# A change to a kernel

A Trainium2 kernel in raw Bass for eight cores. Each change is traced through the code before it is run; then its result is given, and at the end why.

## The inputs

From the reference program:

~~~python
D_MODEL = 1024
BATCH = 1
SEQ = 1024
DEPTH = 2
CHUNK = 64
N_META = 16
N_A = DEPTH // 2
N_B = DEPTH - N_A
A_DK = 128
A_DV = 128
A_HEADS = D_MODEL // A_DK
HGRN_BLOCK = 16
B_HD = 64
B_HEADS = D_MODEL // B_HD
B_KV_HEADS = 4
B_GROUP = B_HEADS // B_KV_HEADS
WINDOW = 128
WIN_CHUNKS = WINDOW // CHUNK
BAND = N_META + WIN_CHUNKS * CHUNK
T5_BUCKETS = 32
T5_MAX_DIST = 128
D_FF = ((8 * D_MODEL + 3 * 256 - 1) // (3 * 256)) * 256
ALPHA = (2.0 * DEPTH) ** 0.25
BETA = (8.0 * DEPTH) ** -0.25
LN_EPS = 1e-5
RMS_EPS = 1e-6
kernel_name = "yoco_hgrn2_swa_sink_deepnorm"
_drawn_inputs = setup_inputs
def setup_inputs(seed: int = 0) -> dict:
    key = jax.random.key(seed)
    ks = jax.random.split(key, 16)
    s = D_MODEL ** -0.5
    nrm = jax.random.normal
    return {
        "x": nrm(ks[0], (BATCH, SEQ, D_MODEL), jnp.float32),
        "meta_tokens": nrm(ks[1], (N_META, D_MODEL), jnp.float32),
        "w_in_a": nrm(ks[2], (N_A, D_MODEL, 4 * D_MODEL), jnp.float32) * s,
        "lb_logits": nrm(ks[3], (N_A, D_MODEL), jnp.float32),
        "gnorm_a": 1.0 + 0.1 * nrm(ks[4], (N_A, A_DV), jnp.float32),
        "w_out_a": nrm(ks[5], (N_A, D_MODEL, D_MODEL), jnp.float32) * s * BETA,
        "w_kv": nrm(ks[6], (D_MODEL, 2 * B_KV_HEADS * B_HD), jnp.float32) * s,
        "w_q_b": nrm(ks[7], (N_B, D_MODEL, B_HEADS * B_HD), jnp.float32) * s,
        "sinks_b": 0.5 * nrm(ks[8], (N_B, B_HEADS), jnp.float32),
        "w_out_b": nrm(ks[9], (N_B, D_MODEL, D_MODEL), jnp.float32) * s * BETA,
        "rel_bias": 0.5 * nrm(ks[10], (T5_BUCKETS, B_HEADS), jnp.float32),
        "w_ffn_in": nrm(ks[11], (DEPTH, D_MODEL, 2 * D_FF), jnp.float32) * s,
        "w_ffn_out": nrm(ks[12], (DEPTH, D_FF, D_MODEL), jnp.float32) * (D_FF ** -0.5) * BETA,
        "ln_gain": 1.0 + 0.1 * nrm(ks[13], (DEPTH, 2, D_MODEL), jnp.float32),
        "ln_bias": 0.02 * nrm(ks[14], (DEPTH, 2, D_MODEL), jnp.float32),
    }
def setup_inputs(seed=0):
    import zlib
    import numpy as np
    out = dict(_drawn_inputs(seed))
    spreads = {}
    factors = {'meta_tokens': 7.627, 'sinks_b': 91.942, 'rel_bias': 2.752}
    for name, (base, spread) in spreads.items():
        noise = np.random.default_rng([zlib.crc32(name.encode()), seed]).standard_normal(out[name].shape)
        drawn = base * np.exp(spread * noise) if base else spread * noise
        out[name] = __import__('jax').numpy.asarray(drawn.astype(out[name].dtype))
    for name, factor in factors.items():
        out[name] = (out[name] * factor).astype(out[name].dtype)
    return out
~~~

## The kernel

This version passes the check below. Parts that the changes do not touch are left out, as marked.

~~~python
import math
from contextlib import ExitStack
import concourse.bass as bass
import numpy as np
from concourse import mybir
F32 = mybir.dt.float32
F32R = mybir.dt.float32r
ACT = mybir.ActivationFunctionType
ALU = mybir.AluOpType
AX = mybir.AxisListType
CORES = 8
P = 128
D = 1024
# ... lines 14 to 20 left out
KEYS = OWN + SIDE
# ... lines 22 to 26 left out
FF = 2816
FW = 256
FG = FF // FW
HD = 64
BH = D // HD
BATCHES = BH // 4
# ... lines 33 to 39 left out
NL = len(LEVELS)
SIDE_LEVELS = 6
SEG = 256
LW = OWN // 2
# ... lines 44 to 50 stand in the diff
RAW_BIAS = 3
RAW_OUT = 2
RING = 6
EXTRA = 5
# ... lines 55 to 57 left out
HEAD_ORDER = [h for pair in PAIRS for h in pair]
# ... lines 59 to 72 left out
def level_constants():
# ... lines 74 to 76 left out
    for h in LEVELS:
        odd = np.arange(P)[np.arange(P) // h % 2 == 1][None, :]
        parts.append((s // h % 2 == 0) & (s // (2 * h) == odd // (2 * h)))
    return np.concatenate([x.astype(np.float32) for x in parts], axis=1)
C_IDENT, C_LATER, C_MASK = 0, P, 2 * P
CONST_W = 2 * P + NL * LW
F_TILES = [8, 7, 6, 0, 1, 5, 4, 3, 2]
I_TILES = [0, 1] + [2 + c for c in reversed(range(HIST))]
STEPS = [[(0, 0), (1, 0), (0, 1), (1, 1)], [(j, 0) for j in range(FG)]]
WIDE = list(range(2, FG))
# ... lines 87 to 89 left out
OUTS_AFTER = {j: [(j - 1, 0), (j - 1, 1)] for j in WIDE}
OUTS_AFTER[2] = [(1, 1)]
OUTS_AFTER[FG - 2] = [(FG - 3, 0)]
OUTS_AFTER[FG - 1] = [(FG - 2, 0), (FG - 1, 0), (FG - 3, 1), (FG - 2, 1), (FG - 1, 1)]
def product_blocks():
    blocks = []
    def panel(name, units, x=None):
        blocks.append((name, [(u, x) for u in units]))
# ... lines 98 to 107 left out
    def ffn(layer):
        steps = STEPS[layer]
        for s, (j, t) in enumerate(steps):
            panel(("in", layer, j, t), [("in", layer, j, k) for k in range(4)])
            if s > 0:
                jo, to = steps[s - 1]
# ... lines 114 to 133 left out
DONE = {}
for _n, (_name, _w, _x) in enumerate(PIECES):
    DONE[_name] = _n + 1
# ... lines 137 to 148 left out
WEIGHTS = [u for u in UNITS if u[0] != "x"]
WEIGHT_NO = {u: n for n, u in enumerate(WEIGHTS)}
# ... lines 151 to 153 left out
MIXER_DONE = DONE[("i", NG - 1, I_TILES[-1])]
def assign_places():
    free = [0] * RING + [MIXER_DONE] * EXTRA + [DONE[("oa", 1, 0, 0)]] * FFN_ONLY
    held, place, before, since = {}, {}, {}, {}
    for u in WEIGHTS:
        ffn_only = [max(f, DONE[("ob", 1, 1)]) if u[1] == 1 else f for f in free[RING + EXTRA:]]
# ... lines 160 to 172 left out
def raw_places():
    places, turn = [], []
    ends = [start for start, _ in RAW_STAGES[1:]] + [len(UNITS)]
    for (start, more), end in zip(RAW_STAGES, ends):
        oldest = (turn.index(places[-1]) + 1) % len(turn) if places else 0
        turn = [len(turn) + i for i in range(more)] + turn[oldest:] + turn[:oldest]
        places += [turn[i % len(turn)] for i in range(end - start)]
    return places
RAW_PLACE = raw_places()
RAW_TURN = [RAW_PLACE[:n + 1].count(RAW_PLACE[n]) for n in range(len(UNITS))]
def raw_before(n):
    earlier = [m for m in range(n) if RAW_PLACE[m] == RAW_PLACE[n]]
    return earlier[-1] if earlier else None
# ... lines 186 to 199 stand in the diff
    points = [("start", 0, None)]
    def after(name, most=None):
        points.append((name, DONE[name], most))
    for g in range(NG):
        for part, tiles in zip("qgfi", ([0, 1], [0, 1], F_TILES, I_TILES)):
            for t in tiles:
                after((part, g, t), 2 if (part, g, t) == ("i", NG - 1, I_TILES[-1]) or part == "f" and t == F_TILES[-1]
                      else None)
    after(("oa", 0, 0, 0), 4)
    after(("oa", 1, 0, 0), 3)
    after(("oa", 1, 1, 0), 1)
    for n, name in enumerate([("oa", 0, 0, 1), ("oa", 0, 0, 1), ("oa", 0, 1, 1), ("oa", 0, 1, 1)]):
        points.append((("rows", n), DONE[name], 1))
    after(("oa", 1, 1, 1), 4)
    def ffn(layer, after_turn, after_in):
        for s, (j, t) in enumerate(STEPS[layer]):
            if s > 0:
                points.append((("turn", layer, j, t), DONE[("in", layer, j, t)] - 2, after_turn))
# ... lines 218 to 231 stand in the diff
    after(("ob", 1, 1), 2)
    ffn(1, 3, 3)
    return points
SPLITS = {}
_n = 0
for _name, _reach, _most in split_points():
    SPLITS[_name] = []
    while _n < len(UNITS) and FREE_AT[UNITS[_n]] <= _reach and (_most is None or len(SPLITS[_name]) < _most):
        SPLITS[_name].append(UNITS[_n])
# ... lines 241 to 245 left out
def trunk(nc, A, out):
    ctx = ExitStack()
    with ctx:
        def sem(name):
            return ctx.enter_context(nc.semaphore(name))
# ... lines 251 to 257 left out
        with ExitStack() as st:
            YH, YL = ([sb(f"{x}0", [P, KT, OWN], F32R, st)] for x in ("YH", "YL"))
            YH.append(sb("YH1", [P, KT, SIDE], F32R, st))
            YL.append(sb("YL1", [P, KT, SIDE], F32R, st))
# ... lines 262 to 265 left out
        const = sb("const", [P, CONST_W])
        ident = const[:, C_IDENT:C_IDENT + P]
# ... lines 268 to 300 left out
            S = sb("S", [P, GW], F32, st)
# ... lines 302 to 305 left out
        with ExitStack() as st:
# ... lines 307 to 326 left out
            sinkB = sb("sinkB", [P, BH], F32, st)
            sm = sb("sm", [P, 2, 4, 4], F32, st)
            with ExitStack() as sa:
                QK = sb("QK", [P, D], F32, sa)
# ... lines 331 to 334 left out
                PR = [sb(f"PR{i}", [P, 4, 1 + KEYS], F32, sa) for i in range(2)]
# ... lines 336 to 340 left out
        bank = [ctx.enter_context(nc.psum_tensor(f"bank{i}", [P, 512], F32)) for i in range(8)]
        lb_dram = nc.dram_tensor("lb_scratch", [2, D], F32)
        bias_dram = nc.dram_tensor("bias_scratch", [BH, P, VEC_W], F32)
        raw_loaded = [sem(f"raw_loaded{i}") for i in range(RAW_FROM[-1])]
        hi_done, gemm = sem("hi_done"), sem("gemm")
        lo_done, lo_done_pool = sem("lo_done"), sem("lo_done_pool")
# ... lines 347 to 357 left out
        def stream(sp):
            for n, u in enumerate(UNITS):
# ... lines 360 to 363 left out
                elif place >= RAW_FROM[4]:
                    sp.wait_ge(gemm, DONE[("ob", 1, 1)])
                elif place >= RAW_FROM[3]:
                    sp.wait_ge(a_lg, BATCHES)
                elif place >= RAW_FROM[2]:
                    sp.wait_ge(gemm, DONE[("kv", 1)])
# ... lines 370 to 385 left out
        def split_hi(act, point):
            for u in SPLITS[point]:
                n = UNIT_NO[u]
                hi, _, _ = places(u)
                act.wait_ge(raw_loaded[RAW_PLACE[n]], 16 * RAW_TURN[n])
                if FREE_AT[u]:
                    act.wait_ge(gemm, FREE_AT[u])
                if PLACE.get(u, 0) >= RING and u not in BEFORE:
                    act.wait_ge(h_k, NG * HIST)
                    act.wait_ge(x_op, NG)
                    act.wait_ge(l_sc, 8 * NG)
                    if PLACE[u] >= RING + EXTRA:
                        act.wait_ge(o_ao, 2 * NG)
                nc.scalar.activation(hi, raw_of(u), ACT.Copy).then_inc(hi_done, 1)
        def split_lo(dve, point):
            for u in SPLITS[point]:
                n = UNIT_NO[u]
                hi, lo, _ = places(u)
                if not LO_POOL[n]:
                    dve.wait_ge(hi_done, n + 1)
                    nc.vector.tensor_tensor(lo, raw_of(u), hi.bitcast(F32), ALU.subtract)\
                        .then_inc(lo_done, 1)
        def split_pool(pool, point):
            for u in SPLITS[point]:
                n = UNIT_NO[u]
                hi, lo, _ = places(u)
                if LO_POOL[n]:
                    pool.wait_ge(hi_done, n + 1)
                    nc.gpsimd.tensor_tensor(lo, raw_of(u), hi.bitcast(F32), ALU.subtract)\
                        .then_inc(lo_done_pool, 1)
        def product(pe, name, xh, xl, rows, to, first=True, last=True, between=None):
            units = dict(BLOCKS)[name]
            for i, (w, x) in enumerate(units):
# ... lines 419 to 430 left out
                m.then_inc(gemm, 1)
                if between and i + 1 in between:
                    between[i + 1]()
        c_load, c_row, c_bias = sem("c_load"), sem("c_row"), sem("c_bias")
        c_ms, c_lb, c_lbs, c_lbB, c_vec, c_vec_s, c_vec_o = (
            sem(x) for x in ("c_ms", "c_lb", "c_lbs", "c_lbB", "c_vec", "c_vec_s", "c_vec_o"))
# ... lines 437 to 439 left out
        (qg_silu, gn_mul, q_tr, q_ev, f_sig, f_half, f_gate, f_tr, p_ln, k_ev, pads) = (
            sem(x) for x in ("qg_silu", "gn_mul", "q_tr", "q_ev", "f_sig", "f_half", "f_gate", "f_tr",
                             "p_ln", "k_ev", "pads"))
        (h_ln, h_car, h_hi, h_lo, h_tri, h_exp, h_k, v_ev, h_st, s_ev) = (
            sem(x) for x in ("h_ln", "h_car", "h_hi", "h_lo", "h_tri", "h_exp", "h_k", "v_ev", "h_st", "s_ev"))
        (l_odd, l_d, l_even, l_op, l_up, l_sc, l_mp, l_pm) = (
            sem(x) for x in ("l_odd", "l_d", "l_even", "l_op", "l_up", "l_sc", "l_mp", "l_pm"))
        (x_q, x_d, x_k, x_qs, x_op, x_mm, x_ev, o_mm, o_sq, o_chain, o_rs, o_ao, o_tr, y_hi, y_lo) = (
            sem(x) for x in ("x_q", "x_d", "x_k", "x_qs", "x_op", "x_mm", "x_ev", "o_mm", "o_sq", "o_chain", "o_rs",
# ... lines 449 to 530 left out
        def keep_clock(rows, cols, to, n):
            for _ in range(n):
                nc.tensor.matmul(to[:, 0:WARM_W], rows, cols, start=True, stop=True)
# ... lines 534 to 622 left out
        def state_scalar(act, g):
# ... lines 624 to 626 left out
            nc.scalar.activation(S[:, :], bank[2][:, :], ACT.Copy, scale=-1.0).then_inc(s_ev, 1)
# ... lines 628 to 634 left out
        def out_split_scalar(act, g, tiles=(0, 1)):
            for t in tiles:
# ... lines 637 to 639 left out
                nc.scalar.activation(YH[t][:, GROUP * g:GROUP * (g + 1), :], src, ACT.Copy).then_inc(y_hi, 1)
        def q_scalar(act, g):
            for t in range(2):
# ... lines 643 to 646 left out
                nc.scalar.activation(to, src, ACT.Copy, scale=float(P) ** -0.5).then_inc(q_ev, 1)
        def mixer_scalar(act):
            split_hi(act, "start")
            act.dma_start(const[:, :], A["const"]).then_inc(c_load, 16)
# ... lines 651 to 655 left out
            for g in range(NG):
                for k, (part, t) in enumerate([("q", 0), ("q", 1), ("g", 0), ("g", 1)]):
                    n = ROWS[t]
                    act.wait_ge(gemm, DONE[(part, g, t)])
# ... lines 660 to 673 left out
                for k, t in enumerate(F_TILES):
                    n = ROWS[t] if t < 2 else P
                    act.wait_ge(gemm, DONE[("f", g, t)])
# ... lines 677 to 706 left out
                def gate_high(k):
# ... lines 708 to 710 left out
                    nc.scalar.activation(LGH[:, :], LG[k % 2][:, :], ACT.Copy).then_inc(h_hi, 1)
# ... lines 712 to 716 left out
                for b, t in enumerate(I_TILES):
                    n = ROWS[t] if t < 2 else P
                    act.wait_ge(gemm, DONE[("i", g, t)])
# ... lines 720 to 729 left out
                    nc.scalar.activation(to, mix_bank("i", g, t), ACT.Copy).then_inc(v_ev, 1)
# ... lines 731 to 754 left out
                nc.scalar.activation(PX[:, :], bank[4][0:CHUNK, :], ACT.Copy).then_inc(x_ev, 1)
# ... lines 756 to 767 left out
        def level_vector(dve, g, i):
# ... lines 769 to 788 left out
            else:
                dve.wait_ge(l_even, g * (NL - 1) + i)
                nc.vector.tensor_tensor(Ee, Ee, Ke, ALU.mult).then_inc(l_op, 1)
# ... lines 792 to 829 left out
        def cross_vector(dve, g):
# ... lines 831 to 842 left out
            nc.vector.tensor_tensor(QS2[:, :, :], QS[:, :, 0:OWN], DP[:, :, :].broadcast_to([P, GROUP, OWN]),
                                    ALU.mult).then_inc(x_op, 1)
        def out_vector(dve, g, tiles=(0, 1)):
            for t in tiles:
# ... lines 847 to 851 left out
                nc.vector.tensor_scalar(ms, ss, 1.0 / P, RMS_EPS, ALU.mult, ALU.add).then_inc(o_chain, 1)
# ... lines 853 to 877 left out
        def lower_bound(dve):
# ... lines 879 to 883 left out
            nc.vector.tensor_tensor(lrow[:, 5, :], lrow[:, 3, :], lrow[:, 4, :], ALU.mult).then_inc(c_lb, 1)
# ... lines 885 to 887 left out
            nc.vector.tensor_scalar(lrow[:, 1, :], lrow[:, 0, :], -1.0, 1.0, ALU.mult, ALU.add).then_inc(c_lb, 1)
# ... lines 889 to 945 left out
        def mixer_gpsimd(pool):
# ... lines 947 to 957 left out
            for g in range(NG):
# ... lines 959 to 976 left out
                for k, t in enumerate(F_TILES):
# ... lines 978 to 980 left out
                    nc.gpsimd.tensor_tensor(f, f, omB[0:n, :], ALU.mult).then_inc(f_half, 1)
# ... lines 982 to 1032 left out
        n_chain = [[sem(f"n{i}_chain{t}") for t in range(2 if i < 2 else 1)] for i in range(4)]
        n_rs = [[sem(f"n{i}_rs{t}") for t in range(2 if i < 2 else 1)] for i in range(4)]
        n_y = [[sem(f"n{i}_y{t}") for t in range(2 if i < 2 else 1)] for i in range(4)]
        n_tr = [[sem(f"n{i}_tr{t}") for t in range(2 if i < 2 else 1)] for i in range(4)]
        n_hi = [[sem(f"n{i}_hi{t}") for t in range(2 if i < 2 else 1)] for i in range(4)]
        n_lo = [[sem(f"n{i}_lo{t}") for t in range(2 if i < 2 else 1)] for i in range(4)]
        r_load = sem("r_load")
        row_load = [sem(f"row_load{i}") for i in range(4)]
        def norm_half(dve, i, t, f):
            banks, ready = NORM_IN[i](t)
            n, c = ROWS[t], n_chain[i][t]
            r = R[t][0:n, 512 * f:512 * (f + 1)]
            dve.wait_ge(gemm, ready[f])
            nc.vector.scalar_tensor_tensor(out=r, in0=r, scalar=ALPHA, in1=bank[banks[f]][0:n, :],
                                           op0=ALU.mult, op1=ALU.add).then_inc(c, 1)
            dve.wait_ge(c, 2 * f + 1)
            nc.vector.bn_stats(stat[0:n, t, 6 * f:6 * f + 6], r).then_inc(c, 1)
        def norm_stats(dve, i, t, between=None, parts=(0, 1)):
# ... lines 1051 to 1060 left out
        def norm_rows(dve, i, t):
# ... lines 1062 to 1066 left out
            for f in range(2):
                nc.vector.scalar_tensor_tensor(out=r[:, half[f]], in0=r[:, half[f]], scalar=mean,
                                               in1=gainB[0:n, half[f]], op0=ALU.subtract, op1=ALU.mult)\
                    .then_inc(c, 1)
            dve.wait_ge(n_rs[i][t], 1)
            for f in range(2):
                dve.wait_ge(c, 7 + f)
                nc.vector.scalar_tensor_tensor(out=r[:, half[f]], in0=r[:, half[f]], scalar=rstd,
                                               in1=biasB[0:n, half[f]], op0=ALU.mult, op1=ALU.add)\
# ... lines 1076 to 1081 left out
        def norm_tensor(pe, i, t, banks, parts=(0, 1)):
            n = ROWS[t]
            for f in parts:
                pe.wait_ge(n_y[i][t], f + 1)
                for k in range(4):
                    m = nc.tensor.transpose(bank[banks[f]][:, k * P:k * P + n],
                                            R[t][0:n, (4 * f + k) * P:(4 * f + k + 1) * P], ident[0:n, 0:n])
                m.then_inc(n_tr[i][t], 1)
        def norm_scalar(act, i, t, banks):
            n = ROWS[t]
            for f in range(2):
# ... lines 1093 to 1101 stand in the diff
                                        ALU.subtract).then_inc(n_lo[i][t], 1)
        ACC = [[4, 5], [6, 7]]
        f_silu, f_hid, f_htr, f_hhi, f_hlo = (
            [sem(f"ffn{layer}_{x}") for layer in range(2)] for x in ("silu", "hid", "htr", "hhi", "hlo"))
        w_in, w_sg, w_su, w_silu, w_hid, w_hh, w_hl = (
            sem(x) for x in ("w_in", "w_sg", "w_su", "w_silu", "w_hid", "w_hh", "w_hl"))
        def hidden_free(act, j):
            last_out = {2: None, 3: (0, 1), 4: (1, 1)}.get(j, (j - RING_H, 1))
            if last_out:
                act.wait_ge(gemm, DONE[("out", 0, *last_out)])
        def wide_in(pe, j, between=None):
# ... lines 1113 to 1122 left out
            if n == 0:
                for w, _ in units:
                    wait_split(pe, UNIT_NO[w])
                for b, m in enumerate(M_ORDER):
                    between[b]()
                    for k in range(KT):
                        i = part(units[k // 2][0], k, m)
                        if b == 3 and k % 2 == 1:
                            i.then_inc(gemm, 1)
# ... lines 1132 to 1134 left out
            for q, (w, _) in enumerate(units):
                wait_split(pe, UNIT_NO[w])
                for b, m in enumerate(M_ORDER):
                    for k in (2 * q, 2 * q + 1):
                        i = part(w, k, m)
                    if b == 3:
                        i.then_inc(gemm, 1)
                    elif q == 3:
                        i.then_inc(w_in, 1)
        def wide_scalar(act, j):
# ... lines 1145 to 1148 left out
            for c in range(2):
# ... lines 1150 to 1152 left out
                nc.scalar.activation(HWH[j % RING_H][:, c, :], HB[c][:, 0:BOTH], ACT.Copy).then_inc(w_hh, 1)
        def wide_vector(dve, j):
# ... lines 1155 to 1158 left out
            def hidden(c):
                dve.wait_ge(w_silu, 2 * n + c + 1)
                dve.wait_ge(w_su, 2 * n + c + 1)
                nc.vector.tensor_tensor(HB[c][:, 0:BOTH], HB[c][:, 0:BOTH], G[c][:, 0:BOTH], ALU.mult).then_inc(w_hid, 1)
# ... lines 1163 to 1172 left out
            dve.wait_ge(gemm, DONE[("in", 0, j, "w")])
# ... lines 1174 to 1179 left out
        def ffn_tensor(pe, layer, norm):
            steps = STEPS[layer]
            def turn(s):
                n = ROWS[steps[s][1]]
                pe.wait_ge(f_hid[layer], s + 1)
                if s >= 2:
                    pe.wait_ge(f_hlo[layer], s - 1)
                for k in range(2):
                    m = nc.tensor.transpose(bank[2 + s % 2][:, k * P:k * P + n], HB[s % 2][0:n, k * P:(k + 1) * P],
                                            ident[0:n, 0:n])
                m.then_inc(f_htr[layer], 1)
            def out(s, between=None, wide=None):
                j, t = wide or steps[s]
                n = ROWS[t]
                if wide:
                    pe.wait_ge(w_hl, 2 * (j - 1))
                    hh, hl = (x[j % RING_H][:, :, OWN * t:OWN * t + n] for x in (HWH, HWL))
                else:
                    pe.wait_ge(f_hlo[layer], s + 1)
                    hh, hl = HH[s % 2], HL[s % 2]
                units = [("out", layer, j, k) for k in range(2)]
                order = [(k, f) for k in range(2) for f in range(2)]
                if j == FG - 1:
                    order = [(k, f) for f in range(2) for k in range(2)]
                for w in units:
                    wait_split(pe, UNIT_NO[w])
                for i, (k, f) in enumerate(order):
                    at = PLACE[units[k]]
                    sh, sl = hh[:, k, 0:n], hl[:, k, 0:n]
                    to = bank[ACC[t][f]][0:n, :]
                    wh, wl = WH[at][:, 512 * f:512 * (f + 1)], WL[at][:, 512 * f:512 * (f + 1)]
                    nc.tensor.matmul(to, sh, wh, start=j == 0 and k == 0, stop=False)
                    nc.tensor.matmul(to, sh, wl, start=False, stop=False)
                    m = nc.tensor.matmul(to, sl, wh, start=False, stop=j == FG - 1 and k == 1)
                    if i % 2 == 1:
                        m.then_inc(gemm, 1)
                    if between and i == 1:
                        between()
            def middle(s):
                if s > 0:
                    turn(s - 1)
                if steps[s][0] == 0:
                    pe.wait_ge(n_lo[norm][steps[s][1]], 2)
            for s, (j, t) in enumerate(steps):
                n = ROWS[t]
                if s == 0 and layer == 1:
                    norm_tensor(pe, norm, 0, ACC[0], [0])
                    keep_clock(ident, const[:, 0:WARM_W], bank[2], NORM_WARM[1])
                    norm_tensor(pe, norm, 0, ACC[0], [1])
                    keep_clock(ident, const[:, 0:WARM_W], bank[2], NORM_WARM[2])
# ... lines 1230 to 1233 left out
                product(pe, ("in", layer, j, t), XH[t], XL[t], n, bank[s % 2][0:n, :], between={2: lambda: middle(s)})
                if layer == 0 and s == 1:
                    norm_tensor(pe, norm, 1, ACC[1])
                if s > 0:
                    early = layer == 1 and s == len(steps) - 1
                    out(s - 1, (lambda: turn(s)) if early else None)
# ... lines 1240 to 1243 left out
            for j in WIDE:
                if j == 2:
                    wide_in(pe, j, [lambda: pe.wait_ge(f_hid[0], last), lambda: (turn(last), pe.wait_ge(f_hlo[0], last)),
                                    lambda: pe.wait_ge(f_hid[0], last + 1), lambda: pe.wait_ge(f_hlo[0], last + 1)])
                    out(last)
# ... lines 1249 to 1258 stand in the diff
                n = ROWS[steps[s][1]]
                act.wait_ge(f_htr[layer], s + 1)
                if s >= 2:
                    act.wait_ge(gemm, DONE[("out", layer, *steps[s - 2])])
                src = bank[2 + s % 2][:, 0:2 * P].rearrange("p (k c) -> p k c", c=P)[:, :, 0:n]
                nc.scalar.activation(HH[s % 2][:, :, 0:n], src, ACT.Copy).then_inc(f_hhi[layer], 1)
            for s, (j, t) in enumerate(steps):
                n = ROWS[t]
                if j == 0:
                    norm_scalar(act, norm, t, ACC[t])
                    if layer == 0 and t == 0:
                        split_hi(act, ("rows", 2))
                        split_hi(act, ("rows", 3))
                        split_hi(act, ("oa", 1, 1, 1))
                    if layer == 1:
                        split_hi(act, ("ob", 1, 1))
                if s > 0:
                    hidden(s - 1)
                    split_hi(act, ("turn", layer, j, t))
                act.wait_ge(gemm, DONE[("in", layer, j, t)])
# ... lines 1279 to 1281 left out
                split_hi(act, ("in", layer, j, t))
            hidden(len(steps) - 1)
            if layer == 0:
                for j in WIDE:
# ... lines 1286 to 1291 stand in the diff
            def hidden(s):
                n = ROWS[steps[s][1]]
                dve.wait_ge(f_hhi[layer], s + 1)
# ... lines 1295 to 1298 left out
            for s, (j, t) in enumerate(steps):
                n = ROWS[t]
                if j == 0:
                    if t == 0:
                        norm_stats(dve, norm, 0, between=(lambda: split_lo(dve, ("ob", 0, 1))) if layer == 1 else None,
                                   parts=(0, 1) if layer == 1 else (1,))
                        norm_rows(dve, norm, 0)
                        if layer == 0:
                            split_lo(dve, ("rows", 0))
                    norm_split_vector(dve, norm, t, ACC[t])
                    if t == 1:
                        split_lo(dve, ("in", 0, 0, 0))
                        split_lo(dve, ("in", 0, 1, 0))
                    if layer == 0 and t == 0:
                        split_lo(dve, ("rows", 1))
                        norm_stats(dve, norm, 1)
                        split_lo(dve, ("rows", 2))
                    if layer == 1:
                        split_lo(dve, ("norm", 2))
                if s > 0:
                    hidden(s - 1)
                if layer == 0 and s == 1:
                    split_lo(dve, ("oa", 1, 1, 1))
                if s > 0:
                    split_lo(dve, ("turn", layer, j, t))
# ... lines 1324 to 1326 left out
                nc.vector.tensor_tensor(HB[s % 2][0:n, :], bank[s % 2][0:n, FW:2 * FW], G[s % 2][0:n, :], ALU.mult)\
                    .then_inc(f_hid[layer], 1)
                if layer == 0 and s == 0:
                    split_lo(dve, ("rows", 3))
                    norm_rows(dve, norm, 1)
                if layer == 1 and s == 0:
                    split_lo(dve, ("ob", 1, 1))
                if layer == 1 or s > 1:
                    split_lo(dve, ("in", layer, j, t))
            hidden(last)
            if layer == 0:
                for j in WIDE:
                    wide_vector(dve, j)
                    split_lo(dve, ("wide", j))
                    if FG - 4 <= j < FG - 1:
# ... lines 1342 to 1348 stand in the diff
            lambda t: (OB, [DONE[("ob", f, 1)] for f in range(2)]),
            lambda t: (ACC[0], [DONE[("out", 1, FG - 1, 0)] - 1 + f for f in range(2)]),
        ]
        OB = [6, 7]
        (a_q, a_kv, a_qtr, a_ktr, a_qev, a_kev, a_sc, a_lg, a_mx, a_nm, a_e, a_rc, a_tr, a_tev0, a_tev1, a_o, a_on,
         a_otr, a_ohi, a_olo, a_bf, a_bfm, a_sk) = (
# ... lines 1355 to 1360 stand in the diff
                pe.wait_ge(a_q, f + 1)
                for k in range(4):
                    c = 4 * f + k
                    m = nc.tensor.transpose(bank[to][:, k * P:(k + 1) * P], QK[:, c * P:(c + 1) * P], ident)
                m.then_inc(a_qtr, 1)
            def k_turn(t, to):
                n = ROWS[t]
                pe.wait_ge(a_kv, t + 1)
                for k in range(2):
                    m = nc.tensor.transpose(bank[to][:, k * P:k * P + n], KK[t][0:n, k * P:(k + 1) * P],
                                            ident[0:n, 0:n])
                m.then_inc(a_ktr, 1)
            def scores(b):
                if b >= 2:
                    pe.wait_ge(a_lg, b - 1)
                for p in range(2):
                    c = 2 * b + p
                    for par in range(2):
                        r = slice(HD * par, HD * (par + 1))
                        m = nc.tensor.matmul(bank[SC[b % 2][par]][:, p * KEYS:(p + 1) * KEYS], QA[r, c, :],
                                             KA[r, c // 4, :], start=True, stop=True)
# ... lines 1382 to 1387 stand in the diff
                for x in range(4):
                    nc.tensor.transpose(bank[0][:, x * P:(x + 1) * P], PR[b % 2][:, x, 1:1 + OWN], ident)
                    m = nc.tensor.transpose(bank[1][0:SIDE, x * P:(x + 1) * P], PR[b % 2][:, x, 1 + OWN:], ident)
                m.then_inc(a_tr, 1)
            def values(b):
                pe.wait_ge(a_tev0, b + 1)
                pe.wait_ge(a_tev1, b + 1)
                if b >= 2:
                    pe.wait_ge(a_on, b - 1)
                for x in range(4):
                    kv = 2 * (b // 2) + x % 2
                    to = bank[2 + b % 2][:, x * HD:(x + 1) * HD]
                    nc.tensor.matmul(to, PT[0][:, x * P:(x + 1) * P], VV[0][:, kv * HD:(kv + 1) * HD],
                                     start=True, stop=False)
                    m = nc.tensor.matmul(to, PT[1][0:SIDE, x * P:(x + 1) * P],
                                         VV[1][0:SIDE, kv * HD:(kv + 1) * HD], start=False, stop=True)
                m.then_inc(a_o, 1)
            def out_turn(f):
                pe.wait_ge(a_on, 2 * f + 2)
                for k in range(4):
                    c = 4 * f + k
                    m = nc.tensor.transpose(bank[4 + f][:, k * P:(k + 1) * P], QK[:, c * P:(c + 1) * P], ident)
                m.then_inc(a_otr, 1)
            def out_b(hf, kh, between=None):
                ks = slice(4 * kh, 4 * kh + 4)
                product(pe, ("ob", hf, kh), YH[0][:, ks, :], YL[0][:, ks, :], P, bank[OB[hf]][:, :], kh == 0, kh == 1,
                        between)
            pe.wait_ge(n_lo[1][0], 1)
            product(pe, ("qb", 0), XH[0], XL[0], P, bank[0][:, :], between={2: lambda: pe.wait_ge(n_lo[1][0], 2)})
            product(pe, ("kv", 0), XH[0], XL[0], P, bank[2][:, :])
            norm_tensor(pe, 1, 1, ACC[1])
            q_turn(0, 4)
            k_turn(0, 5)
            pe.wait_ge(n_lo[1][1], 2)
            product(pe, ("kv", 1), XH[1], XL[1], SIDE, bank[3][0:SIDE, :])
            def first_scores():
# ... lines 1424 to 1444 stand in the diff
            out_b(0, 0)
            values(3)
            out_b(1, 0, {1: lambda: out_turn(1)})
            pe.wait_ge(a_olo, 2)
            for hf in range(2):
# ... lines 1450 to 1459 stand in the diff
                nc.scalar.activation(QA[:, 4 * f:4 * f + 4, :], src, ACT.Copy).then_inc(a_qev, 1)
            def keys(t):
                n = ROWS[t]
                act.wait_ge(gemm, DONE[("kv", t)])
                nc.scalar.activation(KK[t][0:n, :], bank[2 + t][0:n, 0:2 * P], ACT.Copy)
                nc.scalar.activation(VV[t][0:n, :], bank[2 + t][0:n, 2 * P:], ACT.Copy).then_inc(a_kv, 1)
            def keys_turned(t, at):
                n = ROWS[t]
                act.wait_ge(a_ktr, t + 1)
# ... lines 1469 to 1474 stand in the diff
                                             bias=sm[:, b % 2, 1, x:x + 1], accum_out=sm[:, b % 2, 2, x:x + 1])
                m.then_inc(a_e, 1)
            def turned(b):
# ... lines 1478 to 1512 stand in the diff
        def bias_mask(dve, i):
            dve.wait_ge(a_bf, 16 * 5)
            if i == 0:
# ... lines 1516 to 1518 left out
            if i == 2:
                nc.vector.tensor_scalar(BF[0:CHUNK, :, OWN:OWN + CHUNK], BF[0:CHUNK, :, OWN:OWN + CHUNK],
                                        far[0:CHUNK, 0:1], None, ALU.add).then_inc(a_sk, 1)
# ... lines 1522 to 1531 stand in the diff
                    m = nc.vector.tensor_tensor(
                        L.rearrange("p (a two) c -> p a two c", two=2)[:, :, par, 1:], sc,
                        BF[:, 4 * b:4 * b + 4, :].rearrange("p (a two) c -> p a two c", two=2)[:, :, par, :],
                        ALU.add)
# ... lines 1536 to 1543 stand in the diff
                if b > 0:
                    dve.wait_ge(a_o, b)
                nc.vector.tensor_copy(PT[1][0:SIDE, :], bank[1][0:SIDE, :]).then_inc(a_tev1, 1)
                nc.vector.reciprocal(inv, total).then_inc(a_rc, 1)
            def over_total(b):
                dve.wait_ge(a_rc, b + 1)
                dve.wait_ge(a_o, b + 1)
                to = QK[:, b * 4 * HD:(b + 1) * 4 * HD].rearrange("p (a c) -> p a c", c=HD)
                src = bank[2 + b % 2][:, 0:4 * HD].rearrange("p (a c) -> p a c", c=HD)
                inv = sm[:, b % 2, 3, :].rearrange("p (a o) -> p a o", o=1).broadcast_to([P, 4, HD])
                nc.vector.tensor_tensor(to, src, inv, ALU.mult).then_inc(a_on, 1)
            def out_turned(f):
                dve.wait_ge(a_ohi, f + 1)
                src = bank[4 + f].rearrange("p (k c) -> p k c", c=P)
# ... lines 1558 to 1582 stand in the diff
                for name, to in [(("ln_gain", gainB), ("ln_bias", biasB))[x] for x in part]:
                    pool.dma_start(to[:, :], over_rows(name, i * D, D)).then_inc(row_load[i], 16)
            pool.wait_ge(h_st, NG * HIST - 4)
            rows(0, [0])
# ... lines 1587 to 1595 left out
            def bias_by_key():
                parts = [(0, OWN, OWN + CHUNK - 1), (OWN, CHUNK, OWN - 1), (OWN + CHUNK, META, NEAR_W + OWN - 1)]
                for to, w, at in parts:
                    src = bass.AP(bias_dram, at, [[VEC_W - 1, P], [P * VEC_W, BH], [1, w]])
                    pool.dma_start(BF[:, :, to:to + w], src).then_inc(a_bf, 16)
                pool.dma_start(sinkB[:, :], over_rows("sinks", 0, BH)).then_inc(a_bf, 16)
                pool.dma_start(far[:, :], A["far"]).then_inc(a_bf, 16)
            def ffn_splits(layer):
                for s, (j, t) in enumerate(STEPS[layer]):
# ... lines 1605 to 1607 left out
                    if s > 0:
                        split_pool(pool, ("turn", layer, j, t))
# ... lines 1610 to 1612 left out
                    split_pool(pool, ("in", layer, j, t))
                if layer == 0:
                    for j in WIDE:
                        if j == 5:
                            bias_by_key()
                        if j == FG - 1:
                            norm_gpsimd(pool, 1, 0)
                        split_pool(pool, ("wide", j))
            split_pool(pool, ("i", NG - 1, I_TILES[-1]))
            split_pool(pool, ("oa", 0, 0, 0))
            out_gpsimd(pool, NG - 1)
            split_pool(pool, ("oa", 1, 0, 0))
            split_pool(pool, ("oa", 1, 1, 0))
            norm_gpsimd(pool, 0, 0)
            for n in range(4):
                split_pool(pool, ("rows", n))
            norm_gpsimd(pool, 0, 1)
            split_pool(pool, ("oa", 1, 1, 1))
            ffn_splits(0)
            split_pool(pool, ("out", 0, FG - 1, 1))
# ... lines 1633 to 1643 stand in the diff
            split_pool(pool, ("norm", 2))
            split_pool(pool, ("ob", 1, 1))
            ffn_splits(1)
            norm_gpsimd(pool, 3, 0)
        o_out = sem("o_out")
# ... lines 1649 to 1683 left out
def weight_units(a):
    heads = np.concatenate([np.arange(HD) + HD * h for h in HEAD_ORDER])
# ... lines 1686 to 1752 left out
~~~

## The check

Each version is built for the chip and then run in the instruction-level simulator with its race detector on. The run must end, and the outputs must be finite and agree with the reference within bounds. A version can fail by a data race, a semaphore race, a deadlock, NaN or inf, wrong values, a read of memory that it has not written, or a refusal by the build. The simulator fills memory that was never written with NaN and refuses most reads of bytes that still belong to an earlier tile.

## Change 1, to the kernel above

~~~diff
--- before.py
+++ after.py
@@ -44,7 +44,7 @@
 WARM_W = 256
 START_WARM = 9
 NORM_WARM = [8, 2, 1]
-BATCH_WARM = [4, 0, 3, 0]
+BATCH_WARM = [0, 0, 3, 0]
 RAW = 5
 RAW_EXTRA = 1
 RAW_SIDE = 2
@@ -186,14 +186,10 @@
 def lo_on_gpsimd(u):
     if u[0] == "ob":
         return True
-    if u[0] == "kv" or u[0] == "qb" and u[1] == 1:
-        return u[-1] % 2 == 1
-    if u[0] not in ("in", "out"):
+    if u[0] not in ("in", "out") or u[1] == 0:
         return False
-    n = WEIGHT_NO[u] - WEIGHT_NO[("in", u[1], 0, 0)]
-    if u[:3] == ("in", 1, 1) and u[3] == 1:
-        return False
-    return n in (9, 11) if n < 12 else n % 4 == 3
+    n = WEIGHT_NO[u] - WEIGHT_NO[("in", 1, 0, 0)]
+    return n < 3 or n >= 12 and n % 4 == 3
 LO_POOL = [lo_on_gpsimd(u) for u in UNITS]
 LO_COUNT = [LO_POOL[:n + 1].count(LO_POOL[n]) for n in range(len(UNITS))]
 def split_points():
@@ -218,14 +214,16 @@
             after(("in", layer, j, t), 6 if layer == 0 and s < 3 else after_in)
         if layer == 0:
             for j in WIDE:
-                points.append((("wide", j), DONE[("out", 0, *OUTS_AFTER[j][-1])], 0 if j == FG - 1 else 7))
+                points.append((("wide", j), DONE[("out", 0, *OUTS_AFTER[j][-1])], 1 if j == FG - 1 else 7))
     ffn(0, 0, 3)
-    after(("out", 0, FG - 1, 1), 4)
-    after(("qb", 0), 3)
-    after(("kv", 1), 2)
+    for n in range(2):
+        points.append((("rows1", n), DONE[("out", 0, FG - 1, 1)], 1))
+    after(("out", 0, FG - 1, 1), 1)
+    for n in range(3):
+        points.append((("queries", n), DONE[("qb", 0)], [2, 2, 3][n]))
+    after(("kv", 1), 4)
     for b in range(BATCHES):
-        points.append((("batch", b), DONE[("qb", 1)], [1, 0, 3, 2][b]))
-    points.append((("heads", 0), DONE[("qb", 1)], 4))
+        points.append((("batch", b), DONE[("qb", 1)], 1))
     after(("ob", 0, 0), 3)
     after(("ob", 0, 1), 1)
     points.append((("norm", 2), DONE[("ob", 0, 1)], 6))
@@ -1093,9 +1091,11 @@
                 act.wait_ge(n_tr[i][t], f + 1)
                 src = bank[banks[f]].rearrange("p (k c) -> p k c", c=P)[:, :, 0:n]
                 nc.scalar.activation(XH[t][:, 4 * f:4 * f + 4, :], src, ACT.Copy).then_inc(n_hi[i][t], 1)
-        def norm_split_vector(dve, i, t, banks):
+        def norm_split_vector(dve, i, t, banks, between=None):
             n = ROWS[t]
             for f in range(2):
+                if between and f == 1:
+                    between()
                 dve.wait_ge(n_hi[i][t], f + 1)
                 src = bank[banks[f]].rearrange("p (k c) -> p k c", c=P)[:, :, 0:n]
                 nc.vector.tensor_tensor(XL[t][:, 4 * f:4 * f + 4, :], src, XH[t][:, 4 * f:4 * f + 4, :].bitcast(F32),
@@ -1249,10 +1249,11 @@
                     continue
                 wide_in(pe, j)
                 for jo, to in OUTS_AFTER[j]:
+                    turned = None
                     if (jo, to) == (FG - 1, 1):
                         norm_tensor(pe, 1, 0, ACC[0], [0])
-                    out(None, wide=(jo, to))
-            norm_tensor(pe, 1, 0, ACC[0], [1])
+                        turned = lambda: norm_tensor(pe, 1, 0, ACC[0], [1])
+                    out(None, turned, wide=(jo, to))
         def ffn_scalar(act, layer, norm):
             steps = STEPS[layer]
             def hidden(s):
@@ -1286,6 +1287,7 @@
                     wide_scalar(act, j)
                     split_hi(act, ("wide", j))
                 nc.scalar.activation(set_row[0:1, 1:2], tiny[0:1, 0:1], ACT.Exp)
+                split_hi(act, ("rows1", 0))
                 norm_scalar(act, 1, 0, ACC[0])
         def ffn_vector(dve, layer, norm):
             steps = STEPS[layer]
@@ -1342,7 +1344,9 @@
                         bias_mask(dve, j - (FG - 4))
                 norm_stats(dve, 1, 0)
                 norm_rows(dve, 1, 0)
-                norm_split_vector(dve, 1, 0, ACC[0])
+                split_lo(dve, ("rows1", 0))
+                norm_split_vector(dve, 1, 0, ACC[0], lambda: split_lo(dve, ("rows1", 1)))
+                split_lo(dve, ("out", 0, FG - 1, 1))
         NORM_IN = [
             lambda t: (OA[t], [DONE[("oa", t, f, 1)] for f in range(2)]),
             lambda t: (ACC[t], [DONE[("out", 0, FG - 1, t)] - 1 + f for f in range(2)]),
@@ -1355,6 +1359,7 @@
             sem(x) for x in ("a_q", "a_kv", "a_qtr", "a_ktr", "a_qev", "a_kev", "a_sc", "a_lg", "a_mx", "a_nm", "a_e",
                              "a_rc", "a_tr", "a_tev0", "a_tev1", "a_o", "a_on", "a_otr", "a_ohi", "a_olo", "a_bf",
                              "a_bfm", "a_sk"))
+        a_snk = sem("a_snk")
         SC = [[6, 7], [4, 5]]
         def attn_tensor(pe):
             def q_turn(f, to):
@@ -1382,6 +1387,8 @@
                 m.then_inc(a_sc, 1)
             def turn(b):
                 pe.wait_ge(a_e, b + 1)
+                if b == 0:
+                    pe.wait_ge(a_q, 2)
                 if b > 0:
                     pe.wait_ge(a_tev0, b)
                     pe.wait_ge(a_tev1, b)
@@ -1424,21 +1431,21 @@
                 pe.wait_ge(a_qev, 1)
                 pe.wait_ge(a_kev, 2)
                 scores(0)
+                scores(1)
             product(pe, ("qb", 1), XH[0], XL[0], P, bank[1][:, :], between={1: lambda: k_turn(1, 6), 2: first_scores})
-            scores(1)
-            q_turn(1, 2)
             turn(0)
+            pe.wait_ge(a_lg, 1)
+            q_turn(1, 6)
+            values(0)
+            turn(1)
             pe.wait_ge(a_qev, 2)
             scores(2)
-            keep_clock(ident, const[:, 0:WARM_W], bank[3], BATCH_WARM[0])
-            values(0)
-            turn(1)
+            values(1)
             scores(3)
-            values(1)
-            turn(2)
             pe.wait_ge(a_lg, BATCHES)
             out_turn(0)
             keep_clock(ident, const[:, 0:WARM_W], bank[2], BATCH_WARM[2])
+            turn(2)
             values(2)
             turn(3)
             pe.wait_ge(a_olo, 1)
@@ -1450,10 +1457,9 @@
                 out_b(hf, 1)
             keep_clock(ident, const[:, 0:WARM_W], bank[2], NORM_WARM[0])
         def attn_scalar(act):
-            def queries(f):
-                act.wait_ge(gemm, DONE[("qb", f)])
-                nc.scalar.activation(QK[:, 512 * f:512 * (f + 1)], bank[f][:, :], ACT.Copy,
-                                     scale=HD ** -0.5).then_inc(a_q, 1)
+            def queries():
+                act.wait_ge(gemm, DONE[("qb", 0)])
+                nc.scalar.activation(QK[:, 0:512], bank[0][:, :], ACT.Copy, scale=HD ** -0.5).then_inc(a_q, 1)
             def queries_turned(f, at):
                 act.wait_ge(a_qtr, f + 1)
                 src = bank[at].rearrange("p (k c) -> p k c", c=P)
@@ -1469,6 +1475,8 @@
                 src = bank[at][:, 0:2 * P].rearrange("p (k c) -> p k c", c=P)[:, :, 0:n]
                 nc.scalar.activation(KA[:, :, OWN * t:OWN * t + n], src, ACT.Copy).then_inc(a_kev, 1)
             def exps(b):
+                act.wait_ge(a_mx, b + 1)
+                nc.scalar.activation(sm[:, b % 2, 1, :], sm[:, b % 2, 0, :], ACT.Copy, scale=-1.0).then_inc(a_nm, 1)
                 act.wait_ge(a_nm, b + 1)
                 for x in range(4):
                     m = nc.scalar.activation(PR[b % 2][:, x, :], PR[b % 2][:, x, :], ACT.Exp,
@@ -1478,35 +1486,49 @@
                 act.wait_ge(a_tr, b + 1)
                 if b > 0:
                     act.wait_ge(a_o, b)
+                if b + 2 < BATCHES:
+                    sink_column(b + 2)
                 nc.scalar.activation(PT[0][:, :], bank[0][:, :], ACT.Copy).then_inc(a_tev0, 1)
+            def sink_column(b):
+                to = sinkB[:, 4 * b:4 * b + 4].rearrange("p (a o) -> p a o", o=1)
+                return nc.scalar.activation(PR[b % 2][:, :, 0:1], to, ACT.Copy)
             def out_turned(f):
                 act.wait_ge(a_otr, f + 1)
                 src = bank[4 + f].rearrange("p (k c) -> p k c", c=P)
                 nc.scalar.activation(YH[0][:, 4 * f:4 * f + 4, :], src, ACT.Copy).then_inc(a_ohi, 1)
+            split_hi(act, ("rows1", 1))
             split_hi(act, ("out", 0, FG - 1, 1))
-            queries(0)
+            queries()
+            split_hi(act, ("queries", 0))
+            split_hi(act, ("queries", 1))
             keys(0)
             norm_scalar(act, 1, 1, ACC[1])
             queries_turned(0, 4)
             keys_turned(0, 5)
-            split_hi(act, ("qb", 0))
+            act.wait_ge(a_bf, 16 * 5)
+            for b in range(2):
+                m = sink_column(b)
+            m.then_inc(a_snk, 1)
+            split_hi(act, ("queries", 2))
             keys(1)
             keys_turned(1, 6)
             split_hi(act, ("kv", 1))
-            queries(1)
             exps(0)
-            queries_turned(1, 2)
             exps(1)
-            for b in range(BATCHES):
-                turned(b)
-                if b + 2 < BATCHES:
-                    exps(b + 2)
-                if b == BATCHES - 2:
-                    out_turned(0)
-                split_hi(act, ("batch", b))
-            split_hi(act, ("heads", 0))
+            turned(0)
+            queries_turned(1, 6)
+            split_hi(act, ("batch", 0))
+            turned(1)
+            split_hi(act, ("batch", 1))
+            exps(2)
+            out_turned(0)
+            exps(3)
+            turned(2)
+            split_hi(act, ("batch", 2))
+            turned(3)
+            split_hi(act, ("batch", 3))
+            out_turned(1)
             nc.scalar.activation(set_row[0:1, 2:3], tiny[0:1, 0:1], ACT.Silu)
-            out_turned(1)
             split_hi(act, ("ob", 0, 0))
             split_hi(act, ("ob", 0, 1))
             split_hi(act, ("norm", 2))
@@ -1522,10 +1544,12 @@
         def attn_vector(dve):
             def logits(b):
                 L = PR[b % 2]
-                most, neg = sm[:, b % 2, 0, :], sm[:, b % 2, 1, :]
-                if b >= 2:
+                most = sm[:, b % 2, 0, :]
+                if b < 2:
+                    dve.wait_ge(a_snk, 1)
+                else:
                     dve.wait_ge(a_tr, b - 1)
-                nc.vector.tensor_copy(L[:, :, 0:1], sinkB[:, 4 * b:4 * b + 4].rearrange("p (a o) -> p a o", o=1))
+                    dve.wait_ge(a_tev0, b - 1)
                 dve.wait_ge(a_sc, b + 1)
                 for par in range(2):
                     sc = bank[SC[b % 2][par]][:, 0:2 * KEYS].rearrange("p (a c) -> p a c", c=KEYS)
@@ -1536,8 +1560,6 @@
                 m.then_inc(a_lg, 1)
                 dve.wait_ge(a_lg, b + 1)
                 nc.vector.tensor_reduce(most, L[:, :, :], AX.X, ALU.max).then_inc(a_mx, 1)
-                dve.wait_ge(a_mx, b + 1)
-                nc.vector.tensor_scalar(neg, most, -1.0, None, ALU.mult).then_inc(a_nm, 1)
             def turned(b):
                 total, inv = sm[:, b % 2, 2, :], sm[:, b % 2, 3, :]
                 dve.wait_ge(a_tr, b + 1)
@@ -1558,25 +1580,30 @@
                 nc.vector.tensor_tensor(YL[0][:, 4 * f:4 * f + 4, :], src, YH[0][:, 4 * f:4 * f + 4, :].bitcast(F32),
                                         ALU.subtract).then_inc(a_olo, 1)
             norm_stats(dve, 1, 1)
-            split_lo(dve, ("out", 0, FG - 1, 1))
             norm_rows(dve, 1, 1)
+            split_lo(dve, ("queries", 0))
             norm_split_vector(dve, 1, 1, ACC[1])
-            split_lo(dve, ("qb", 0))
+            split_lo(dve, ("queries", 1))
             dve.wait_ge(a_sk, 1)
             dve.wait_ge(a_bfm, 2)
             split_lo(dve, ("kv", 1))
             logits(0)
             logits(1)
-            for b in range(BATCHES):
-                turned(b)
-                if b + 2 < BATCHES:
-                    logits(b + 2)
-                if b == BATCHES - 2:
-                    out_turned(0)
-                over_total(b)
-                split_lo(dve, ("batch", b))
-            split_lo(dve, ("heads", 0))
+            dve.wait_ge(gemm, DONE[("qb", 1)])
+            nc.vector.tensor_scalar(QK[:, 512:1024], bank[1][:, :], HD ** -0.5, None, ALU.mult).then_inc(a_q, 1)
+            turned(0)
+            over_total(0)
+            turned(1)
+            logits(2)
+            over_total(1)
+            logits(3)
+            out_turned(0)
+            turned(2)
+            over_total(2)
+            turned(3)
+            over_total(3)
             out_turned(1)
+            split_lo(dve, ("batch", 3))
             split_lo(dve, ("ob", 0, 0))
         def later_gpsimd(pool):
             def rows(i, part=(0, 1)):
@@ -1633,11 +1660,10 @@
             norm_gpsimd(pool, 1, 1)
             rows_used(1)
             rows(2)
-            for point in [("qb", 0), ("kv", 1)]:
+            for point in [("queries", 2), ("kv", 1)]:
                 split_pool(pool, point)
             for b in range(BATCHES):
                 split_pool(pool, ("batch", b))
-            split_pool(pool, ("heads", 0))
             split_pool(pool, ("ob", 0, 0))
             split_pool(pool, ("ob", 0, 1))
             norm_gpsimd(pool, 2, 0)
~~~

### Trace

1. Hunks in order.
- `BATCH_WARM[0]` goes from 4 to 0.
- `lo_on_gpsimd` drops kv, qb and layer 0, and for layer 1 gives `n < 3 or n >= 12 and n % 4 == 3`.
- Split points are renamed: `rows1`, `queries`, single-unit `batch`; `heads` goes; `("wide", FG-1)` gets 1.
- `norm_split_vector` gains `between`.
- The second half of the norm-1 transpose moves inside the last `out`.
- ACT and DVE gain `rows1` splits.
- `a_snk` is new, and `turn(0)` waits `a_q` 2.
- PE order: `scores(1)` is early, `q_turn(1, 6)` replaces bank 2, `turn(2)` is later.
- ACT takes the negated maximum and the sink column; DVE takes the second query half.
- The DVE and pool split lists change.

2. Are all units still split? The old caps from `("wide", FG-1)` to `heads` sum to 0+4+3+2+(1+0+3+2)+4 = 19. The new sum is 1+(1+1)+1+(2+2+3)+4+4 = 19, so the later points start at the same unit, provided FREE_AT lets every cap fill.

3. Does each low part have an engine? DVE skips `("queries", 2)` and batches 0 to 2; the pool skips `rows1` and queries 0 and 1. Old ACT `keys(0)` stood before the `("qb", 0)` split, so all of kv was split by the `out` point. If that point ended exactly at kv, the new points fall as: wide, rows1 and out = kv 0..3; queries 0 and 1 = qb1 0..3; queries 2 = ob 0..2; kv point = ob 3..6; batch 0 = ob 7; batches 1..3 = in 0..2. Every skipped DVE list then holds only pool units (`ob`, `n < 3`), and every skipped pool list only DVE units. The placing lines are left out, but the lists fit this alignment throughout.

4. Does the one unit at `("wide", FG-1)` close a cycle? DVE's `split_lo` there precedes `norm_stats(dve, 1, 0)`. PE waits `n_y` before `out (FG-1,1)`. A unit whose FREE_AT were that last `out` would lock all three engines. Blocks freed before it include in 10 (four places), out 8 and out 9, and only out 10's two places are freed last. An earliest-free choice gives an early count; the choice itself is in unseen lines, so nothing printed makes the cycle.

5. Norm transposes inside `out(None, turned, ...)`: `between` fires at i = 1 and writes bank 5 while accumulation goes to banks 6 and 7. It needs `n_y[1][0] >= 2`, from DVE `norm_rows`, whose inputs are the `(FG-1, 0)` sums already issued. DVE then does f = 0, waits for the `rows1` 1 high part, and does f = 1. ACT does both norm halves and then that split. No engine there waits on a later DVE half, so the loop does not close.

6. Sink column. Who writes PR column 0 before the maximum? ACT waits `a_bf` 80 (five DMAs at 16: three bias parts, sinks, far), writes b = 0 and 1, and increments `a_snk` on the second; the Trainium skill calls the ScalarE queue strict FIFO. DVE `logits(0)` and `logits(1)` wait `a_snk` 1. For b = 2, ACT `turned(0)` has waited `a_tr` 1 (which follows `a_e` 1), writes column 0, and then increments `a_tev0` to 1. `logits(2)` waits `a_tr` 1 and `a_tev0` 1. For b = 3 both waits are 2. Write and read are ordered.

7. Negated maximum: ACT waits `a_mx` b+1, writes `sm[..,1,:]`, and waits its own `a_nm` before the exps use it as bias. `logits(2)` overwrites `sm[..,0,:]` only after `a_tr` 1, hence after `exps(0)`. `exps(2)` overwrites the totals of slot 0; DVE's reciprocal of `turned(0)` precedes `logits(2)`, whose `a_mx` 3 gates it. `turned(2)` rewrites inv slot 0 after `over_total(0)`. No overwrite is early.

8. Query half. ACT raises `a_q` to 1; DVE raises it to 2 after `DONE[("qb", 1)]`, which PE reaches only after `q_turn(0, 4)` met `a_q` 1. So the two increments are ordered. `turn(0)` overwrites banks 0 and 1 after `a_q` 2, when both readers are done. DVE reads PSUM once and writes SBUF, which is legal. `over_total(2)` overwrites QK 512:768 after `a_o` 3, behind `q_turn(1)`.

9. Banks of the PE order. `scores(0)` uses 6 and 7, `scores(1)` uses 4 and 5. Before them `a_qev` 1 and `a_kev` 2 free banks 4, 5 and 6, and `n_lo[1][1]` 2, waited before the kv 1 product, frees bank 7. `scores(1)` needs QA rows c = 2, 3, held in the first four. `q_turn(1, 6)` waits `a_lg` 1, so `logits(0)` has read bank 6. `scores(2)` waits `a_qev` 2. `scores(3)` waits `a_lg` 2 inside. `out_turn(0)` writes bank 4 after `a_lg` 4. The kept `keep_clock` on bank 2 follows `a_on` 2. `values(0)` overwrites bank 2 after `a_kv`, `values(1)` bank 3 likewise. These are all clear.

10. Deadlock by the trip. ACT: `exps(0)`, `exps(1)`, `turned(0)`, `queries_turned(1)`, `turned(1)`, `exps(2)`, `out_turned(0)`, `exps(3)`, `turned(2)`. PE: `turn(0)`, `q_turn(1)`, `values(0)`, `turn(1)`, `scores(2)`, `values(1)`, `scores(3)`, `out_turn(0)`, `turn(2)`. DVE: query half, `turned(0)`, `over_total(0)`, `turned(1)`, `logits(2)`, `over_total(1)`, `logits(3)`, `out_turned(0)`. `out_turn(0)` needs `a_on` 2 and `a_lg` 4, both before DVE's wait for `a_ohi` 1. ACT's `out_turned(0)` has `exps(2)` just ahead of it and waits for that `out_turn(0)`. The last trip is straight: `turn(3)` needs `a_tev0` and `a_tev1` at 3, `values(3)` needs 4. It advances.

11. Raw slots: do the earlier ob splits wait on a slot that `a_lg` BATCHES frees? ob 3..6 are now split before `exps(0)`, and ob 7 before `turned(1)`; `logits(3)` needs that `turned(1)`. If one of those units sat at `place >= RAW_FROM[3]`, ACT would stop for ever. RAW_STAGES is left out. From in 0 on the wait is harmless, since `a_lg` 4 needs nothing after ACT's `turned(1)`. If each of these units reuses one of six ordinary slots, whose low part is done earlier, no printed line forces the stall.

12. Forecast: banks, PR, sm and QK are all ordered. The riskiest new access is ACT's sink column against DVE's maximum, closed by `dve.wait_ge(a_snk, 1)` and `dve.wait_ge(a_tev0, b - 1)`. The remaining doubt is a hang from unseen slot tables, first in step 11 and then in step 4; a pass is the likelier result.

Verdict before the run: it passes the check (chance of passing: 71 in 100).

### Result

The version passed the check.

## Why change 1 passed

A near version failed with a data race:

~~~text
PsumBankConflict: PSUM bank conflict (core 0): PE WRITE(bank2) and the earlier Activation READ(bank2) both use PSUM bank 2, partitions 0-31, and nothing orders them: the earlier instruction is Activation instruction #392 and engine PE is only synchronized with Activation instructions through #391.
Prior Instruction I-5370 : ACT Activation out=[dt.float32@QA_set+512:[[1024, 128], [1, 512]]] in=[dt.float32@bank2_set:[[512, 128], [1, 512]], 0, 1, 0] func=ActivationFunctionType.Copy  update:S[a_qev]++1
[cut]
~~~

From that version to this one:

~~~diff
--- before.py
+++ after.py
@@ -1435,5 +1435,6 @@
             product(pe, ("qb", 1), XH[0], XL[0], P, bank[1][:, :], between={1: lambda: k_turn(1, 6), 2: first_scores})
             turn(0)
-            q_turn(1, 2)
+            pe.wait_ge(a_lg, 1)
+            q_turn(1, 6)
             values(0)
             turn(1)
@@ -1516,5 +1517,5 @@
             exps(1)
             turned(0)
-            queries_turned(1, 2)
+            queries_turned(1, 6)
             split_hi(act, ("batch", 0))
             turned(1)
~~~

Bank reuse in the reordered attention start was the easiest place to break. The near version turned the second query half through bank 2 (`q_turn(1, 2)`, `queries_turned(1, 2)`), and the next PE writer of bank 2 is `values(0)`. That waits `a_tev0` 1, which ACT raises in `turned(0)`, just before the copy out of bank 2.

The message fits this. The unordered read is Activation #392, which writes `QA_set+512` and raises `a_qev`, and PE is synchronized only through #391, likely the `turned(0)` copy. The PE instruction is cut, so `values(0)` is likely rather than named. `pe.wait_ge(a_qev, 2)` would order it, but it comes later, before `scores(2)`. In the kernel before the change, that wait stood between `q_turn(1, 2)` and `values(0)`.

The passing version uses bank 6. `pe.wait_ge(a_lg, 1)` lets `logits(0)` finish reading it. Its next PE writer is `scores(2)`, behind `pe.wait_ge(a_qev, 2)`. Bank 2 then needs only its earlier `keys(0)` read ordered, and `a_kv` does that.

The deciding rule, in the message and the Trainium skill's PSUM page, is that two engines' accesses to one bank and quadrant must be ordered. Only the waits in the code supply that order here. Chip behaviour was not run.

The trace in hindsight. The forecast was right. Step 9 decided it. It gives `q_turn(1, 6)` its `a_lg` 1, `scores(2)` its `a_qev` 2, and the bank 2 write of `values(0)` its `a_kv`. It does not spell out that bank 2 would have been unsafe for the turned queries, which is what the near run shows.

The recount agrees: 19 units under both sets of caps, `a_bf` at 80, and `over_total(2)` on QK 512:768.

Steps 3, 4 and 11 rested on left-out placing and raw-slot lines: the alignment of the split lists, the unit at `("wide", FG-1)`, and the six slots. The pass settles that neither hang doubt occurs in the simulator. It does not confirm the guessed alignment.

To carry over. When PE work is reordered around a shared PSUM bank, find the next writer of that bank and check that a wait ahead of it covers the last reader's access. An increment the same engine raised one instruction earlier does not cover it.
